# A change to a kernel

A Trainium2 kernel in raw Bass. Each change is traced through the code before it is run; then its result is given, and at the end why.

## The inputs

From the reference program:

~~~python
D_MODEL = 1024
BATCH = 1
SEQ = 256
DEPTH = 1
N_META = 16
EPS = 1e-6
MLA_HEADS = 8
Q_LORA = 384
KV_LORA = 256
QK_NOPE = 64
QK_ROPE = 32
V_DIM = 64
ROPE_BASE = 10000.0
Q_BLOCK = 128
LRU_WIDTH = D_MODEL
LRU_BLOCKS = 8
LRU_BW = LRU_WIDTH // LRU_BLOCKS
CONV_WIDTH = 4
LRU_C = 8.0
N_EXPERTS = 32
TOP_K = 4
D_FF = D_MODEL
SWIGLU_ALPHA = 1.702
SWIGLU_LIMIT = 7.0
EXPERT_BLOCK = 128
OFF_CQ = 0
OFF_CKV = OFF_CQ + Q_LORA
OFF_KR = OFF_CKV + KV_LORA
OFF_RX = OFF_KR + QK_ROPE
OFF_RG = OFF_RX + LRU_WIDTH
OFF_GATE = OFF_RG + LRU_WIDTH
D_IN = OFF_GATE + 2 * D_MODEL
kernel_name = 'hybrid_mla_rglru_moe_meta'
_drawn_inputs = setup_inputs
def setup_inputs(seed: int = 0) -> dict:
    key = jax.random.key(seed)
    ks = jax.random.split(key, 32)
    f32 = jnp.float32
    def nrm(k, shape, scale):
        return jax.random.normal(k, shape, f32) * scale
    def gain(k, shape):
        return 1.0 + 0.01 * jax.random.normal(k, shape, f32)
    L = DEPTH
    a0 = jax.random.uniform(ks[13], (L, LRU_WIDTH), f32, 0.9, 0.999)
    return {
        'x': nrm(ks[0], (BATCH, SEQ, D_MODEL), 1.0),
        'meta_tokens': nrm(ks[1], (N_META, D_MODEL), 1.0),
        'norm_mix_g': gain(ks[2], (L, D_MODEL)),
        'w_in': nrm(ks[3], (L, D_MODEL, D_IN), D_MODEL ** -0.5),
        'b_gate': nrm(ks[4], (L, 2 * D_MODEL), 0.02),
        'q_norm_g': gain(ks[5], (L, Q_LORA)),
        'w_uq': nrm(ks[6], (L, Q_LORA, MLA_HEADS * (QK_NOPE + QK_ROPE)), Q_LORA ** -0.5),
        'kv_norm_g': gain(ks[7], (L, KV_LORA)),
        'w_ukv': nrm(ks[8], (L, KV_LORA, MLA_HEADS * (QK_NOPE + V_DIM)), KV_LORA ** -0.5),
        'w_ao': nrm(ks[9], (L, MLA_HEADS * V_DIM, D_MODEL), (MLA_HEADS * V_DIM) ** -0.5),
        'conv_w': nrm(ks[10], (L, CONV_WIDTH, LRU_WIDTH), CONV_WIDTH ** -0.5),
        'conv_b': nrm(ks[11], (L, LRU_WIDTH), 0.02),
        'w_rg_a': nrm(ks[12], (L, LRU_BLOCKS, LRU_BW, LRU_BW), LRU_BW ** -0.5),
        'b_rg_a': nrm(ks[14], (L, LRU_WIDTH), 0.02),
        'w_rg_x': nrm(ks[15], (L, LRU_BLOCKS, LRU_BW, LRU_BW), LRU_BW ** -0.5),
        'b_rg_x': nrm(ks[16], (L, LRU_WIDTH), 0.02),
        'rg_lambda': jnp.log(a0) - jnp.log1p(-a0),
        'w_ro': nrm(ks[17], (L, LRU_WIDTH, D_MODEL), LRU_WIDTH ** -0.5),
        'w_out': nrm(ks[18], (L, D_MODEL, D_MODEL), D_MODEL ** -0.5),
        'norm_ffn_g': gain(ks[19], (L, D_MODEL)),
        'w_router': nrm(ks[20], (L, D_MODEL, N_EXPERTS), D_MODEL ** -0.5),
        'b_router': nrm(ks[21], (L, N_EXPERTS), 0.01),
        'w_up': nrm(ks[22], (L, N_EXPERTS, D_MODEL, 2 * D_FF), D_MODEL ** -0.5),
        'b_up': nrm(ks[23], (L, N_EXPERTS, 2 * D_FF), 0.02),
        'w_down': nrm(ks[24], (L, N_EXPERTS, D_FF, D_MODEL), D_FF ** -0.5),
        'b_down': nrm(ks[25], (L, N_EXPERTS, D_MODEL), 0.02),
        'norm_final_g': gain(ks[26], (D_MODEL,)),
    }
def setup_inputs(seed=0):
    import zlib
    import numpy as np
    out = dict(_drawn_inputs(seed))
    spreads = {}
    factors = {'b_gate': 3.245,
     'q_norm_g': 4.503,
     'kv_norm_g': 3.686,
     'b_rg_a': 33.802,
     'b_rg_x': 13.977,
     'b_up': 5.218,
     'b_down': 20.99,
     'norm_final_g': 176.431,
     'conv_b': 3.084,
     'norm_ffn_g': 3.097,
     'b_router': 4.33}
    for name, (base, spread) in spreads.items():
        noise = np.random.default_rng([zlib.crc32(name.encode()), seed]).standard_normal(out[name].shape)
        drawn = base * np.exp(spread * noise) if base else spread * noise
        out[name] = __import__('jax').numpy.asarray(drawn.astype(out[name].dtype))
    for name, factor in factors.items():
        out[name] = (out[name] * factor).astype(out[name].dtype)
    return out
~~~

## The kernel

This version passes the check below. Parts that the changes do not touch are left out, as marked.

~~~python
import math
from contextlib import ExitStack
import numpy as np
import concourse.bass as bass
from concourse import mybir
F32 = mybir.dt.float32
I32 = mybir.dt.int32
ALU = mybir.AluOpType
ACT = mybir.ActivationFunctionType
AX_X = mybir.AxisListType.X
P = 128
D = 1024
N_META = 16
SEQ = 256
T = SEQ + N_META
EPS = 1e-6
HEADS = 8
Q_LORA, KV_LORA = 384, 256
NOPE, ROPE, VD = 64, 32, 64
QD = NOPE + ROPE
# ... lines 21 to 23 left out
E = 32
TOP_K = 4
# ... lines 26 to 33 left out
KT = D // P
QT = Q_LORA // P
KVT = KV_LORA // P
TT = SEQ // P
SCALE = (NOPE + ROPE) ** -0.5
GELU_C = math.sqrt(2.0 / math.pi)
MASKED = -3.0e38
SLOTS = 16
SLOT = 2048
CAP = 64
BLOCKS = SEQ // CAP
UNROLL = 4
GROUPS = E // UNROLL
PER_EXPERT = 12
SPAN = 2
UNITS_E = PER_EXPERT // SPAN
NCOL = E * BLOCKS + UNROLL
# ... lines 51 to 58 left out
CA = {}
# ... lines 60 to 64 left out
CB = {}
_n = 0
for _name, _w in (("upper", 128), ("slot_id", 128), ("pick", NCOL), ("block_base", NCOL)):
    CB[_name] = (_n, _n + _w)
    _n += _w
NCB = _n
def constants():
    a = np.zeros((P, NCA), np.float32)
    a[:, slice(*CA["ident"])] = np.eye(P, dtype=np.float32)
    q, k = np.arange(P)[:, None], np.arange(P)[None, :]
    a[:, CA["mask"][0] + 144:CA["mask"][1]] = np.where(k <= q, 0.0, MASKED)
# ... lines 76 to 78 left out
    rot = np.zeros((ROPE, ROPE), np.float32)
    for r in range(half):
        rot[r + half, r] = -1.0
        rot[r, r + half] = 1.0
    a[NOPE:QD, slice(*CA["rot"])] = rot
    inv = (np.float32(ROPE_BASE) ** (-np.arange(0, ROPE, 2, dtype=np.float32) / np.float32(ROPE))).astype(np.float32)
    ang = np.arange(T, dtype=np.float32)[:, None] * inv[None, :]
    a[NOPE:QD, slice(*CA["cos"])] = np.tile(np.cos(ang).astype(np.float32).T, (2, 1))
    a[NOPE:QD, slice(*CA["sin"])] = np.tile(np.sin(ang).astype(np.float32).T, (2, 1))
    b = np.zeros((P, NCB), np.float32)
    b[:, slice(*CB["upper"])] = np.triu(np.ones((P, P), np.float32), 1)
    b[:, slice(*CB["slot_id"])] = np.arange(P) % CAP
    n = np.arange(NCOL)
    b[:, slice(*CB["pick"])] = (n[None, :] % E == np.arange(P)[:, None] % E)
    b[:, slice(*CB["block_base"])] = CAP * (n // E)
    return a, b
def mixer_loads():
    loads = [("in", 0, 256), ("in", 256, 256), ("in", 512, 160), ("in", OFF_RX, 256), ("in", OFF_RG, 256),
             ("uq", 0, 384), ("uq", 384, 384), ("ukv", 0, 1024), ("gates", 0, 2)]
    for p in range(1, 4):
        loads += [("in", OFF_RX + 256 * p, 256), ("in", OFF_RG + 256 * p, 256), ("gates", 2 * p, 2)]
    loads += [("in", OFF_GATE + D + 256 * p, 256) for p in range(4)]
# ... lines 101 to 108 left out
def load_width(kind, w):
    return {"in": KT * w, "ro": KT * w, "uq": QT * w, "ukv": KVT * w, "ao": 4 * w, "out": 2 * D, "gates": 4 * P}[kind]
def pack_mixer(g):
    packed = np.zeros((M0, P, SLOT), np.float32)
# ... lines 113 to 122 left out
def layer(nc, x_in, xT_in, vec_in, ca_in, cb_in, w_mix,
          norm_ffn_g, w_router, b_router, w_exp, b_up, b_down, norm_final_g, out):
    with ExitStack() as ctx:
        def sb(name, shape, dt=F32):
            return ctx.enter_context(nc.sbuf_tensor(name, shape, dt))
        def sem(name):
            return ctx.enter_context(nc.semaphore(name))
# ... lines 130 to 134 left out
        SPARE = 32
        work = sb("work", [P, WORK])
        ps = ctx.enter_context(nc.psum_tensor("ps", [P, 8, 512], F32))
        at = [0]
        def view(n, start=None):
            a = at[0] if start is None else start
            if start is None:
                at[0] += n
            assert a + n <= WORK, (a, n)
            return work[:, a:a + n]
# ... lines 145 to 171 left out
        sqq = view(QT * SEQ, rg_at + 4 * D - 768).rearrange("p (k t) -> p k t", k=QT)
# ... lines 173 to 182 left out
        UNIT = SPAN * SLOT
        LATE = SPARE + 4 * UNIT
        xn2 = view(TT * D, LATE).rearrange("p (i d) -> p i d", i=TT)
        sqx = xn2
        gfin = xn2[:, 0, :]
        X = view(TT * D, LATE + 2048).rearrange("p (i d) -> p i d", i=TT)
        hg = view(512, LATE + 2048)
        hl = view(512, LATE + 2560)
        sg = view(512, LATE + 3072)
        actT = view(512, LATE + 3584).rearrange("p (j t) -> p j t", j=4)
# ... lines 193 to 216 stand in the diff
        slot_id = ca[:, late_ca + 528:late_ca + 656]
        pick_e = ca[:, late_ca + 656:late_ca + 656 + NCOL]
        flag_i = sb("flag_i", [1, 1], I32)
        def ring_unit(j):
            s = (M0 + SPAN * j) % SLOTS
            return ring[:, s:s + SPAN, :].rearrange("p s n -> p (s n)")
        def spare_unit(j):
            return view(UNIT, SPARE + UNIT * j)
# ... lines 225 to 229 left out
        PAIR += [view(2 * UNIT, SPARE), ring[:, (M0 + 12) % SLOTS:(M0 + 12) % SLOTS + 4, :].rearrange("p s n -> p (s n)"),
                 view(2 * UNIT, SPARE + 2 * UNIT)]
        junk = RING[1][:, 0:D]
        fin = RING[0][:, 0:TT * D].rearrange("p (i d) -> p i d", i=TT)
        ident = ca[:, slice(*CA["ident"])]
        ones = ca[:, slice(*CA["ones"])]
        maskc = ca[:, slice(*CA["mask"])]
# ... lines 237 to 244 left out
        def col(n):
            a = sm_n[0]
            sm_n[0] += n
            assert sm_n[0] <= 160
            return small[:, a:a + n]
        hc2 = col(8)
        hc = col(8)
        nhc = col(8)
        hba = col(8)
        hbx = col(8)
        hbg = col(16)
        sp = col(32)
        dummy = col(1)
        epsc = col(1)
        mx = col(4)
        nmx = col(4)
# ... lines 261 to 270 stand in the diff
        ssh = col(4)
        rsf = col(2)
        slot_loaded = [sem(f"slot_loaded{s}") for s in range(SLOTS)]
        unit_loaded = [sem(f"unit{r}_loaded") for r in range(2 * UNITS_E)]
        pair_loaded = [sem(f"pair{q}_loaded") for q in range(UNITS_E)]
        weights_used = sem("weights_used")
        const_in, vec_in_s, x_in_s = (
            sem(n) for n in ("const_in", "vec_in_s", "x_in_s"))
        xT_in_s = [sem(f"xT_in{c}") for c in range(4)]
        moe_in, bdn_in, gfin_in = (
            sem(n) for n in ("moe_in", "bdn_in", "gfin_in"))
        dve_chain = sem("dve_chain")
        softplus_in, sp_exp, hc_ready, consts_set = (
            sem(n) for n in ("softplus_in", "sp_exp", "hc_ready", "consts_set"))
        xsq_act, xsq_dve, xsum_done, xstd_done, xn_ready = (
            sem(n) for n in ("xsq_act", "xsq_dve", "xsum_done", "xstd_done", "xn_ready"))
        rstd_ready, rstd_done, sel0_ready, logits_read = (
            sem(n) for n in ("rstd_ready", "rstd_done", "sel0_ready", "logits_read"))
        xs_read = sem("xs_read")
        proj_done, proj_read, lora_sq, lora_sum, lora_var = (
            sem(n) for n in ("proj_done", "proj_read", "lora_sq", "lora_sum", "lora_var"))
        lora_std, lora_ready, krot_done, qrot_done, rope_ready = (
            sem(n) for n in ("lora_std", "lora_ready", "krot_done", "qrot_done", "rope_ready"))
        scores_done, scores_read, rowmax_ready, exp_done, probs_ready = (
            sem(n) for n in ("scores_done", "scores_read", "rowmax_ready", "exp_done", "probs_ready"))
        probsT_done, probsT_ready, attn_done, attn_ready = (
            sem(n) for n in ("probsT_done", "probsT_ready", "attn_done", "attn_ready"))
        conv_ready, gelu_arg, gelu_tanh, gelu_free, lru_tanh = (
            sem(n) for n in ("conv_ready", "gelu_arg", "gelu_tanh", "gelu_free", "lru_tanh"))
        lru_arg, lru_sqrt, recurrence_done = (
            sem(n) for n in ("lru_arg", "lru_sqrt", "recurrence_done"))
        branch_done, branch_read, out_done, h_half, h_sumsq = (
            sem(n) for n in ("branch_done", "branch_read", "out_done", "h_half", "h_sumsq"))
        h_var, h_std, xn2_ready = (
# ... lines 305 to 312 stand in the diff
            sem(n) for n in ("gather_done", "xeT_ready", "seeded", "counts_read"))
        gpickT_done, gpickT_ready, hidden_read, glu_ready, sig_done = (
            sem(n) for n in ("gpickT_done", "gpickT_ready", "hidden_read", "glu_ready", "sig_done"))
        lin_ready, act_ready, actT_done, actT_ready, y_ready = (
            sem(n) for n in ("lin_ready", "act_ready", "actT_done", "actT_ready", "y_ready"))
        turn2_done, turn2_ready, y2_ready, last_scat = (
            sem(n) for n in ("turn2_done", "turn2_ready", "y2_ready", "last_scat"))
        f_sumsq, f_std, f_rs, gained, fin_dve, fin_act, out_stored = (
            sem(n) for n in ("f_sumsq", "f_std", "f_rs", "gained", "fin_dve", "fin_act", "out_stored"))
        more_done = sem("more_done")
# ... lines 323 to 342 left out
        def _(spe):
            for c in (0, 2):
                spe.dma_start(xT[:, 2 * c:2 * c + 2, :], xT_in[:, 2 * c:2 * c + 2, :]).then_inc(xT_in_s[c], 16)
            spe.dma_start(vec[:, :], vec_in[:, :]).then_inc(vec_in_s, 16)
            for n, (kind, a, w) in enumerate(LOADS):
                s = n % SLOTS
                if n >= SLOTS:
                    spe.wait_ge(weights_used, n - SLOTS + 1)
                used = load_width(kind, w)
                spe.dma_start(ring[:, s, 0:used], w_mix[n, :, 0:used]).then_inc(slot_loaded[s], 16)
                if n == 5:
                    for k in range(TT):
                        spe.dma_start(X[:, k, :], x_in[0, P * k:P * k + P, :]).then_inc(x_in_s, 16)
            def fetch(n, c):
                r = UNITS_E * (n % 2) + c
                spe.dma_start(RING[r], w_exp[n, c // 2, :, UNIT * (c % 2):UNIT * (c % 2) + UNIT]).then_inc(unit_loaded[r], 16)
            for c in range(6):
                spe.wait_ge(weights_used, M0 - SLOTS + SPAN * (c + 1))
                fetch(0, c)
            spe.wait_ge(proj_done, len(jobs))
            spe.wait_ge(attn_ready, NU)
            fetch(1, 0)
            fetch(1, 1)
            spe.wait_ge(branch_read, 16)
            fetch(1, 5)
# ... lines 368 to 374 stand in the diff
                spe.dma_start(RING[0][:, SLOT * h:SLOT * h + SLOT], w_exp[2, 0, :, SLOT * h:SLOT * h + SLOT])\
                   .then_inc(unit_loaded[0], 16)
            for n, c in [(2, c) for c in range(1, UNITS_E)] + [(3, c) for c in range(UNITS_E)]:
                spe.wait_ge(weights_used, M0 + PER_EXPERT * (n - 2) + SPAN * (c + 1))
                fetch(n, c)
            def fetch_pair(it, u, p):
                spe.dma_start(PAIR[3 * (u % 2) + p], w_exp[it * UNROLL + (u + 4), p, :, :])\
                   .then_inc(pair_loaded[3 * (u % 2) + p], 16)
            with spe.Fori(0, (E - 8) // UNROLL) as it:
                for u in range(UNROLL):
                    for p in range(3):
                        spe.wait_ge(weights_used, it * (UNROLL * PER_EXPERT) + (M0 + PER_EXPERT * (u + 2) + 4 * (p + 1)))
                        fetch_pair(it, u, p)
            for u in range(2):
                for p in range(3):
                    spe.wait_ge(weights_used, M0 + PER_EXPERT * (E - 6 + u) + 4 * (p + 1))
                    fetch_pair((E - 8) // UNROLL, u, p)
            for n, c in [(E - 2, c) for c in range(4)] + [(E - 1, c) for c in range(4)] + [(E - 2, 4), (E - 2, 5)]:
                spe.wait_ge(weights_used, M0 + PER_EXPERT * (n - 2) + SPAN * (c + 1))
                fetch(n, c)
            for t in range(4):
                spe.wait_ge(weights_used, M0 + PER_EXPERT * (E - 3) + KT + SPAN * (t // 2 + 1))
                spe.dma_start(RING[10 + t // 2][:, SLOT * (t % 2):SLOT * (t % 2) + SLOT],
                              w_exp[E - 1, 2, :, SLOT * t:SLOT * t + SLOT]).then_inc(slot_loaded[8 + t], 16)
            spe.wait_ge(flag_ready, 1)
            over = spe.value_load(flag_i[0:1, 0:1], min_val=0, max_val=1)
            with spe.If(over > 0):
                with spe.Fori(0, BLOCKS - 1) as j:
                    with spe.Fori(0, E) as e:
                        spe.wait_ge(weights_used, j * (E * PER_EXPERT) + e * PER_EXPERT + (M0 + E * PER_EXPERT))
# ... lines 405 to 407 left out
                spe.wait_ge(more_done, (BLOCKS - 1) * E + 1)
            spe.wait_ge(gather_done, E)
            spe.dma_start(gfin, norm_final_g.rearrange("(a d) -> a d", a=1).broadcast_to([P, D])).then_inc(gfin_in, 16)
            for i in range(TT):
                for c, ready in ((0, fin_dve), (1, fin_act)):
                    spe.wait_ge(ready, i + 1)
                    spe.dma_start(out[0, P * i:P * i + P, 512 * c:512 * c + 512], fin[:, i, 512 * c:512 * c + 512])\
                       .then_inc(out_stored, 16)
            spe.wait_ge(out_stored, 16 * 2 * TT)
        @block.tensor
        def _(pe):
# ... lines 419 to 644 left out
            for p in range(4):
                for i in (2 * p, 2 * p + 1):
                    project(("gr", i), OFF_GATE + D + P * i, P, N_META, T, last=(i % 2 == 1))
# ... lines 648 to 651 left out
            for g in range(2):
# ... lines 653 to 658 left out
                for i in range(4):
                    b = branch_begin()
                    for k in range(4):
                        ins = nc.tensor.matmul(ps[:, b, 0:SEQ], wv[:, k, P * i:P * i + P], oT[:, k, :],
                                               start=(k == 0), stop=(k == 3))
                        if k == 0:
# ... lines 665 to 685 stand in the diff
                for r in range(4):
                    n = load_at[("out", 2 * r)]
                    if i == 0:
                        wait_load(n)
                        if r == 3:
# ... lines 691 to 694 left out
                            ins = nc.tensor.matmul(ps[:, 2 * i + c, :], mT[:, 2 * r + k, P * i:P * i + P],
                                                   wv[:, k, 512 * c:512 * c + 512],
                                                   start=(r == 0 and k == 0), stop=(r == 3 and k == 1))
                            if i == 0 and k == 0 and c == 0:
                                settle(ins)
# ... lines 700 to 712 stand in the diff
                    nc.tensor.matmul(ps[CAP * c:CAP * c + CAP, b, :], sel[E * q:E * q + E, par, :],
                                     bup[E * q:E * q + E, :], start=True, stop=False)
# ... lines 715 to 727 stand in the diff
            nc.tensor.matmul(ps[:, 3, 0:E], ones, selm[:, 1, :], start=False, stop=True).then_inc(pos_done, 1)
            def gather(h):
                for j in range(4):
                    for i in range(TT):
                        ins = nc.tensor.matmul(ps[:, 3 - h, P * j:P * j + P], xn2[:, i, P * (4 * h + j):P * (4 * h + j) + P],
                                               pick[:, i, :, :], start=(i == 0), stop=(i == TT - 1))
                return ins
# ... lines 735 to 738 left out
            def scatter(i, rows, turned):
                for c in range(2):
                    ins = nc.tensor.matmul(ps[:, 4 + 2 * i + c, :], turned[CAP * c:CAP * c + CAP, i, :],
                                           rows[CAP * c:CAP * c + CAP, :], start=False, stop=True,
# ... lines 743 to 807 left out
            def odd(n, unit_of):
# ... lines 809 to 819 left out
                pe.wait_ge(pick_ready, n + 3)
                gather(0).then_inc(gather_done, 1)
                pe.wait_ge(gpickT_ready, n + 1)
                gather(1).then_inc(gather_done, 1)
                pe.wait_ge(hidden_read, n + 1)
                up_bias(0)
                pe.wait_ge(xeT_ready, n + 3)
# ... lines 827 to 843 stand in the diff
                        ins = nc.tensor.transpose(ps[:, 2, P * i:P * i + P], gate[:, i, 0:P], ident)
                    ins.then_inc(gateT_done, 1)
                if k == 6:
                    pe.wait_ge(y_ready, 1)
                    pe.wait_ge(bdn_in, 32)
                    for i in range(TT):
                        for c in range(2):
                            nc.tensor.matmul(ps[:, 4 + 2 * i + c, :], gpickT[CAP * c:CAP * c + E, i, :], y[CAP * c:CAP * c + E, :],
# ... lines 852 to 923 left out
            with pe.If(over > 0):
                with pe.Fori(0, BLOCKS - 1) as j:
                    with pe.Fori(0, E) as e:
# ... lines 927 to 930 left out
                        gather(1).then_inc(gather_done, 1)
# ... lines 932 to 945 left out
        def _(act):
# ... lines 947 to 951 left out
            for c in (0, 2):
                act.wait_ge(xT_in_s[c], 16)
                nc.scalar.activation(xsq[:, 2 * c:2 * c + 2, :], xT[:, 2 * c:2 * c + 2, :], ACT.Square).then_inc(xsq_act, 1)
            act.wait_ge(xsum_done, 1)
            nc.scalar.activation(rx_std, ps[:, 7, 0:T // 4], ACT.Sqrt, bias=epsc, scale=1.0 / D).then_inc(xstd_done, 1)
            act.wait_ge(softplus_in, 1)
            nc.scalar.activation(sp[:, 0:8], sp[:, 0:8], ACT.Exp, scale=-1.0).then_inc(sp_exp, 1)
# ... lines 959 to 1015 left out
            def attention_read(s):
                if s >= 2:
# ... lines 1018 to 1020 left out
                    nc.scalar.activation(oT[:, g, P * b:P * b + P], ps[:, 3, 0:P], ACT.Copy).then_inc(attn_ready, 1)
# ... lines 1022 to 1029 left out
            def attention_exp(s):
# ... lines 1031 to 1034 left out
                for c in range(2):
                    j = 2 * (s % 2) + c
                    ins = nc.scalar.activation(S[:, s % 2, c, 0:nk(b)], S[:, s % 2, c, 0:nk(b)], ACT.Exp, bias=nmx[:, j:j + 1],
                                               accum_out=sm[:, j:j + 1])
                ins.then_inc(exp_done, 1)
            def moe_loads(job):
# ... lines 1041 to 1044 left out
                if job == ("gr", 4):
                    act.dma_start(wr, w_router[0].rearrange("(k p) e -> p k e", p=P)).then_inc(moe_in, 16)
                if job == ("gr", 5):
                    act.dma_start(brt, b_router[0:1, :].broadcast_to([P, E])).then_inc(moe_in, 16)
                if job == ("gr", 6):
                    act.dma_start(upper, cb_in[:, slice(*CB["upper"])]).then_inc(moe_in, 16)
                if job == ("gr", 7):
                    act.dma_start(block_base, cb_in[:, slice(*CB["block_base"])]).then_inc(moe_in, 16)
                if job == ("ga", 0):
                    act.wait_ge(attn_ready, NU)
                    act.dma_start(gffn, norm_ffn_g[0:1, :].broadcast_to([P, D])).then_inc(moe_in, 16)
                if job == ("ga", 1):
                    act.dma_start(slot_id, cb_in[:, slice(*CB["slot_id"])]).then_inc(moe_in, 16)
                if job == ("ga", 2):
                    act.dma_start(pick_e, cb_in[:, slice(*CB["pick"])]).then_inc(moe_in, 16)
            def gelu(p):
                act.wait_ge(gelu_arg, p + 1)
                nc.scalar.activation(ug, ug, ACT.Tanh, scale=GELU_C).then_inc(gelu_tanh, 1)
            def decay(p):
# ... lines 1064 to 1066 left out
                for k in range(2):
                    i = 2 * p + k
                    nc.scalar.activation(av[:, k, :], tr[:, k, :], ACT.Exp, bias=hc[:, i:i + 1], scale=hc[:, i:i + 1])
                    nc.scalar.activation(th[:, k, :], tr[:, k, :], ACT.Tanh, bias=nhc[:, i:i + 1],
                                         scale=nhc[:, i:i + 1])
                    ins = nc.scalar.activation(tr[:, k, :], tr[:, k, :], ACT.Exp, bias=hc2[:, i:i + 1],
                                               scale=hc2[:, i:i + 1])
                ins.then_inc(lru_tanh, 1)
            def input_scale(p):
                act.wait_ge(lru_arg, p + 1)
                nc.scalar.activation(th, th, ACT.Sqrt, scale=0.25).then_inc(lru_sqrt, 1)
            for job in jobs:
                read(job)
                moe_loads(job)
                if job == ("rx", 1):
                    act.wait_ge(lora_var, 2)
                    nc.scalar.activation(rq, rq, ACT.Sqrt).then_inc(lora_std, 1)
                    nc.scalar.activation(rk, rk, ACT.Sqrt).then_inc(lora_std, 1)
# ... lines 1085 to 1087 left out
                    decay(job[1] // 2)
                    if job[1] > 1:
                        gelu(job[1] // 2)
                if job in step_after:
                    attention_read(step_after[job])
# ... lines 1093 to 1112 stand in the diff
                nc.scalar.activation(xeT[:, 4 * h:4 * h + 4, :], ps[:, 3 - h, :].rearrange("p (j t) -> p j t", j=4),
                                     ACT.Copy).then_inc(xeT_ready, 1)
            def read_route(turned, bank):
                return nc.scalar.activation(turned, ps[:, bank, 0:SEQ].rearrange("p (i t) -> p i t", i=TT), ACT.Copy)
            def read_act(n, turned, banks, o):
                for h in range(2):
                    act.wait_ge(actT_done, n * 2 + (h + 1))
                    nc.scalar.activation(turned[:, 2 * h:2 * h + 2, :],
# ... lines 1121 to 1134 stand in the diff
                act.wait_ge(glu_ready, n + 1)
                nc.scalar.activation(sg, hg, ACT.Sigmoid, scale=ALPHA).then_inc(sig_done, 1)
                act.wait_ge(gpickT_done, n + 1)
                read_route(gpickT, 2).then_inc(gpickT_ready, 1)
                read_act(n, actT, (3, 2), (0, 0))
                act.wait_ge(weights_used, n * PER_EXPERT + (M0 + PER_EXPERT))
                nc.scalar.activation(y, ps[:, 3, :], ACT.Copy).then_inc(y_ready, 1)
            def odd(n):
# ... lines 1143 to 1145 left out
                nc.scalar.activation(sg, hg, ACT.Sigmoid, scale=ALPHA).then_inc(sig_done, 1)
                for h in range(2):
                    act.wait_ge(gather_done, n + (h + 2))
                    read_gather(h)
                read_act(n, actT, (3, 2), (0, 0))
                act.wait_ge(weights_used, n * PER_EXPERT + (M0 + PER_EXPERT))
                nc.scalar.activation(y, ps[:, 3, :], ACT.Copy).then_inc(y_ready, 1)
# ... lines 1153 to 1162 left out
            nc.scalar.activation(sg, hg, ACT.Sigmoid, scale=ALPHA).then_inc(sig_done, 1)
# ... lines 1164 to 1167 left out
            nc.scalar.activation(sg, hg, ACT.Sigmoid, scale=ALPHA).then_inc(sig_done, 1)
# ... lines 1169 to 1172 left out
            nc.scalar.activation(y, ps[:, 3, :], ACT.Copy).then_inc(y_ready, 1)
            act.wait_ge(weights_used, M0 + E * PER_EXPERT)
            nc.scalar.activation(y2, ps[:, 1, :], ACT.Copy).then_inc(y2_ready, 1)
            with act.If(over > 0):
                with act.Fori(0, BLOCKS - 1) as j:
                    with act.Fori(0, E) as e:
                        n = j * E + e + E
                        act.wait_ge(gather_done, n + 1)
# ... lines 1181 to 1187 left out
                        nc.scalar.activation(sg, hg, ACT.Sigmoid, scale=ALPHA).then_inc(sig_done, 1)
                        read_act(n, actT, (3, 2), (0, 0))
                        act.wait_ge(weights_used, n * PER_EXPERT + (M0 + PER_EXPERT))
                        nc.scalar.activation(y, ps[:, 3, :], ACT.Copy).then_inc(y_ready, 1)
                act.wait_ge(more_done, (BLOCKS - 1) * E + 1)
            nc.scalar.activation(rs2[:, 0:1], rs2[:, 0:1], ACT.Sqrt)
            for i in range(TT):
# ... lines 1195 to 1197 left out
                nc.scalar.activation(junk.rearrange("p (c n) -> p c n", c=2), ps[:, 4 + 2 * i:6 + 2 * i, :], ACT.Square,
                                     accum_out=ssf[:, i:i + 1]).then_inc(f_sumsq, 1)
                act.wait_ge(f_sumsq, i + 1)
                nc.scalar.activation(rsf[:, i:i + 1], ssf[:, i:i + 1], ACT.Sqrt, bias=epsc, scale=1.0 / D).then_inc(f_std, 1)
# ... lines 1202 to 1207 left out
        def _(dve):
            chain = [0]
            def link(ins):
                chain[0] += 1
                ins.then_inc(dve_chain, 1)
                dve.wait_ge(dve_chain, chain[0])
# ... lines 1214 to 1216 left out
            V.memset(ones, 1.0).then_inc(consts_set, 1)
# ... lines 1218 to 1279 left out
            V.tensor_scalar(rq, ps[:, 4, 0:SEQ], 1.0 / Q_LORA, EPS, ALU.mult, ALU.add).then_inc(lora_var, 1)
            V.tensor_scalar(rk, ps[:, 5, 0:T], 1.0 / KV_LORA, EPS, ALU.mult, ALU.add).then_inc(lora_var, 1)
# ... lines 1282 to 1322 left out
            def gelu_end(p):
                dve.wait_ge(gelu_tanh, p + 1)
                V.scalar_tensor_tensor(out=gel[:, 2 * p:2 * p + 2, :], in0=ug, scalar=1.0, in1=xg,
                                       op0=ALU.add, op1=ALU.mult).then_inc(gelu_free, 1)
            def recur_arg(p):
# ... lines 1328 to 1330 left out
                V.scalar_tensor_tensor(out=th, in0=tr, scalar=1.0, in1=th, op0=ALU.add, op1=ALU.mult).then_inc(lru_arg, 1)
# ... lines 1332 to 1340 left out
            def softmax_in(s):
# ... lines 1342 to 1347 left out
                V.scalar_tensor_tensor(out=S[:, k, :, 0:w], in0=ps[:, 4:6, 0:w], scalar=SCALE,
                                       in1=maskc[:, T - w:T].rearrange("p (a t) -> p a t", a=1).broadcast_to([P, 2, w]),
                                       op0=ALU.mult, op1=ALU.add).then_inc(scores_read, 1)
# ... lines 1351 to 1369 left out
            def merge_rec(i):
                dve.wait_ge(proj_read, JOB[("gr", i)] + 1)
                dve.wait_ge(branch_done, i + 1)
                V.scalar_tensor_tensor(out=mT[:, i, :], in0=mT[:, i, :], scalar=1.0, in1=ps[:, (7, 3)[i % 2], 0:SEQ],
                                       op0=ALU.add, op1=ALU.mult).then_inc(branch_read, 1)
            def merge_attn(i):
# ... lines 1376 to 1379 left out
                V.tensor_tensor(mT[:, i, :], mT[:, i, :], ta[:, i % 4, :], ALU.add).then_inc(branch_read, 1)
# ... lines 1381 to 1403 left out
            def pick_tokens(n):
                at_slot = slot_id.rearrange("p (i u t) -> p i u t", i=1, u=2).broadcast_to([P, TT, 2, CAP])
                wanted = posm[:, :, bass.ds(n, 2)].rearrange("p i (u t) -> p i u t", t=1).broadcast_to([P, TT, 2, CAP])
                return V.tensor_tensor(pick, at_slot, wanted, ALU.is_equal)
            def route(n):
                for i in range(TT):
                    ins = V.tensor_scalar(gpick[:, i, :], slot_id, posm[:, i, bass.ds(n, 1)], gate[:, i, bass.ds(n, 1)],
                                          ALU.is_equal, ALU.mult)
                return ins
            def select(n, par):
                return V.tensor_scalar(sel[:, par, :], ones[:, 0:CAP], pick_e[:, bass.ds(n, 1)], None, ALU.mult)
# ... lines 1415 to 1427 stand in the diff
                if i == 0:
                    dve.wait_ge(out_done, 1)
                else:
                    dve.wait_ge(weights_used, M0)
                for c in range(2):
                    xi = X[:, i, 512 * c:512 * c + 512]
                    ins = V.scalar_tensor_tensor(out=xi, in0=ps[:, 2 * i + c, :], scalar=0.5, in1=xi,
                                                 op0=ALU.mult, op1=ALU.add)
                    ins.then_inc(h_half, 1)
                if i == 0:
                    dve.wait_ge(moe_in, 16 * 11)
                    g8 = vec[:, VEC_AT["norm_ffn_g"]:VEC_AT["norm_ffn_g"] + KT].rearrange("p (k a) -> p k a", a=1)
# ... lines 1440 to 1485 stand in the diff
            link(V.reciprocal(esum, esum))
            for i in range(TT):
                for j in range(BLOCKS + 1):
                    w = min(E, NCOL - E * j)
                    ins = V.tensor_scalar(gate[:, i, E * j:E * j + w], lg[:, i, 0:w], esum[:, i:i + 1], None, ALU.mult)
            ins.then_inc(gate_ready, 1)
            dve.wait_ge(gate_ready, 1)
            route(0)
            select(1, 1).then_inc(route_ready, 1)
            dve.wait_ge(counts_read, 1)
            link(V.tensor_reduce(cmax[:, 0:1], counts, AX_X, ALU.max))
            link(V.tensor_scalar(cmax[:, 1:2], cmax[:, 0:1], CAP + 0.5, None, ALU.is_gt))
            V.tensor_copy(flag_i[0:1, 0:1], cmax[0:1, 1:2]).then_inc(flag_ready, 1)
            def activation(n, used):
                dve.wait_ge(weights_used, used)
                V.tensor_scalar(hg, ps[:, 0, :], LIMIT, None, ALU.min).then_inc(glu_ready, 1)
                V.tensor_scalar(hl, ps[:, 1, :], LIMIT, -LIMIT, ALU.min, ALU.max).then_inc(hidden_read, 1)
                dve.wait_ge(hidden_read, n + 1)
                V.scalar_tensor_tensor(out=hl, in0=hl, scalar=1.0, in1=hg, op0=ALU.add, op1=ALU.mult)\
                 .then_inc(lin_ready, 1)
                dve.wait_ge(lin_ready, n + 1)
                dve.wait_ge(sig_done, n + 1)
                V.tensor_tensor(hl, hl, sg, ALU.mult).then_inc(act_ready, 1)
            def even(n):
                dve.wait_ge(gather_done, n + 2)
                pick_tokens(n + 2).then_inc(pick_ready, 2)
# ... lines 1512 to 1520 left out
            dve.wait_ge(gather_done, 2)
            pick_tokens(2).then_inc(pick_ready, 2)
# ... lines 1523 to 1591 left out
~~~

## The check

Each version is built for the chip and then run in the instruction-level simulator with its race detector on. The run must end, and the outputs must be finite and agree with the reference within bounds. A version can fail by a data race, a semaphore race, a deadlock, NaN or inf, wrong values, a read of memory that it has not written, or a refusal by the build. The simulator fills memory that was never written with NaN and refuses most reads of bytes that still belong to an earlier tile.

## Change 1, to the kernel above

~~~diff
--- before.py
+++ after.py
@@ -193,24 +193,27 @@
         y = view(512, LATE + 3584)
         bup = view(512, LATE + 4096)
         sel = view(2 * CAP, LATE + 4608).rearrange("p (b t) -> p b t", b=2)
+        selm = view(TT * E, LATE + 4608 + CAP).rearrange("p (i e) -> p i e", i=TT)
         xeT = view(KT * P, LATE + 4736).rearrange("p (k t) -> p k t", k=KT)
         hT = view(KT * P, LATE + 4736).rearrange("p (k t) -> p k t", k=KT)
         actT2 = view(512, LATE + 4736).rearrange("p (j t) -> p j t", j=4)
         gpickT = view(TT * P, LATE + 5760).rearrange("p (i t) -> p i t", i=TT)
         wr = view(KT * E, LATE + 5760).rearrange("p (k e) -> p k e", k=KT)
-        tmp = view(6 * E, LATE + 5760).rearrange("p (k e) -> p k e", k=6)
-        selm = view(TT * E, LATE + 5952).rearrange("p (i e) -> p i e", i=TT)
+        rank = view(TT * E, LATE + 5760).rearrange("p (i e) -> p i e", i=TT)
         pick = view(TT * P, LATE + 6016).rearrange("p (i u t) -> p i u t", i=TT, u=2)
         upper = view(P, LATE + 6016)
+        logT = view(P, LATE + 6144)
         gpick = view(TT * P, LATE + 6272).rearrange("p (i t) -> p i t", i=TT)
-        lg = view(TT * E, LATE + 6272).rearrange("p (i e) -> p i e", i=TT)
-        brt = view(E, LATE + 6336)
-        block_base = view(NCOL, LATE + 6368)
+        lgs = view(TT * (TOP_K + E), LATE + 6272).rearrange("p (i e) -> p i e", i=TT)
+        lg = lgs[:, :, TOP_K:]
+        brt = view(E, LATE + 6344)
+        block_base = view(NCOL, LATE + 6376)
         assert LATE + 6528 <= WORK
         counts = view(E, 0)
         y2 = hg
         gpickT2 = view(TT * P, LATE + 3072).rearrange("p (i t) -> p i t", i=TT)
         gffn = view(D, SPARE + 2 * UNIT)
+        topless = view(TT * (TOP_K + E), SPARE + 2 * UNIT + D).rearrange("p (i e) -> p i e", i=TT)
         late_ca = CA["mask"][0]
         posm = ca[:, late_ca:late_ca + TT * NCOL].rearrange("p (i n) -> p i n", i=TT)
         gate = ca[:, late_ca + 264:late_ca + 264 + TT * NCOL].rearrange("p (i n) -> p i n", i=TT)
@@ -261,10 +264,11 @@
         sm = col(4)
         rsm = col(4)
         ss2 = col(2)
+        ss2h = col(1)
+        ssb = col(1)
         rs2 = col(2)
         top8 = col(16)
         nm1 = col(2)
-        ngt = col(2)
         esum = col(2)
         cmax = col(2)
         ssf = col(2)
@@ -305,8 +309,8 @@
             sem(n) for n in ("h_var", "h_std", "xn2_ready"))
         wr_ready, hT_done, hT_ready, hT_ready2, logits_done = (
             sem(n) for n in ("wr_ready", "hT_done", "hT_ready", "hT_ready2", "logits_done"))
-        mask_ready, gexp_done, pos_done, pos_done_read, gate_ready = (
-            sem(n) for n in ("mask_ready", "gexp_done", "pos_done", "pos_done_read", "gate_ready"))
+        mask_ready, gexp_done, pos_done, logT_done, logT_ready, gate_ready = (
+            sem(n) for n in ("mask_ready", "gexp_done", "pos_done", "logT_done", "logT_ready", "gate_ready"))
         gateT_done, flag_ready, pick_ready, route_ready = (
             sem(n) for n in ("gateT_done", "flag_ready", "pick_ready", "route_ready"))
         gather_done, xeT_ready, seeded, counts_read = (
@@ -368,7 +372,7 @@
             for c in (2, 3):
                 spe.wait_ge(weights_used, M0 - SLOTS + SPAN * (c + 5))
                 fetch(1, c)
-            spe.wait_ge(xn2_ready, TT)
+            spe.wait_ge(xn2_ready, TT + 1)
             fetch(1, 4)
             for h in range(SPAN):
                 spe.wait_ge(weights_used, M0 + h + 1)
@@ -665,21 +669,23 @@
                             settle(ins)
                     ins.then_inc(branch_done, 1)
                 owed[0] += 1
-            def turn_h(i):
-                for k in range(KT):
-                    if k % 4 == 0:
-                        pe.wait_ge(h_half, 2 * i + k // 4 + 1)
-                    ins = nc.tensor.transpose(ps[:, 4 + 2 * i + k // 4, P * (k % 4):P * (k % 4) + P],
+            def turn_h(i, c):
+                pe.wait_ge(h_half, 2 * i + c + 1)
+                for k in range(4 * c, 4 * c + 4):
+                    ins = nc.tensor.transpose(ps[:, 4 + 2 * i + c, P * (k % 4):P * (k % 4) + P],
                                               X[:, i, P * k:P * k + P], ident)
-                    if k % 4 == 3:
-                        ins.then_inc(hT_done, 1)
+                ins.then_inc(hT_done, 1)
             def router(i):
                 pe.wait_ge(hT_ready, i + 1)
                 for k in range(KT):
                     if k == 4:
                         pe.wait_ge(hT_ready2, i + 1)
-                    ins = nc.tensor.matmul(ps[:, i, 0:E], hT[:, k, :], wr[:, k, :], start=(k == 0), stop=(k == KT - 1))
-                ins.then_inc(logits_done, 1)
+                    q = E * (k % 4)
+                    ins = nc.tensor.matmul(ps[q:q + E, 0, 0:P], wr[:, k, :], hT[:, k, :], start=(k < 4), stop=(k >= 4))
+                ins.then_inc(logT_done, 1)
+            def fold(i):
+                pe.wait_ge(logT_ready, i + 1)
+                nc.tensor.matmul(ps[:, 1, E * i:E * i + E], logT, pick_e[:, 0:E], start=True, stop=True).then_inc(logits_done, 1)
             pe.wait_ge(proj_read, len(jobs))
             pe.wait_ge(branch_read, 15)
             for i in range(TT):
@@ -700,13 +706,15 @@
                     if i == 1:
                         ins.then_inc(weights_used, 1)
                         if r == 2:
-                            turn_h(0)
+                            turn_h(0, 0)
+                            turn_h(0, 1)
                 if i == 0:
                     ins.then_inc(out_done, 1)
             pe.wait_ge(wr_ready, 1)
             router(0)
-            turn_h(1)
-            router(1)
+            turn_h(1, 0)
+            fold(0)
+            turn_h(1, 1)
             def up_bias(par):
                 for q in range(4):
                     c, b = q % 2, q // 2
@@ -715,13 +723,15 @@
             def seed(i, c):
                 return nc.tensor.matmul(ps[:, 4 + 2 * i + c, :], ident, X[:, i, 512 * c:512 * c + 512], start=True, stop=True)
             seed(0, 0)
+            router(1)
+            fold(1)
             pe.wait_ge(sel0_ready, 1)
             pe.wait_ge(logits_read, 1)
             up_bias(0)
-            seed(0, 1)
             pe.wait_ge(mask_ready, 1)
             nc.tensor.matmul(ps[:, 2, 0:E], upper, selm[:, 0, :], start=True, stop=True)
             nc.tensor.matmul(ps[:, 2, E:2 * E], ones, selm[:, 0, :], start=True, stop=False, skip_group_check=True)
+            pe.wait_ge(mask_ready, 2)
             nc.tensor.matmul(ps[:, 2, E:2 * E], upper, selm[:, 1, :], start=False, stop=True, skip_group_check=True)\
               .then_inc(pos_done, 1)
             nc.tensor.matmul(ps[:, 3, 0:E], ones, selm[:, 0, :], start=True, stop=False)
@@ -827,17 +837,22 @@
                 pe.wait_ge(act_ready, n + 1)
                 turn_act()
                 down(n, unit_of)
-            seed(1, 0)
             pe.wait_ge(xn2_ready, TT)
             pe.wait_ge(pick_ready, 2)
             pe.wait_ge(counts_read, 1)
             gather(0).then_inc(gather_done, 1)
-            gather(1).then_inc(gather_done, 1)
             seed(1, 1).then_inc(seeded, 1)
             def first_start(k):
                 if k % 4 == 0:
                     pe.wait_ge(xeT_ready, k // 4 + 1)
             def first_between(k):
+                if k == 1:
+                    pe.wait_ge(xn2_ready, TT + 1)
+                    gather(1).then_inc(gather_done, 1)
+                if k == 2:
+                    seed(0, 1)
+                if k == 3:
+                    seed(1, 0)
                 if k == 4:
                     pe.wait_ge(gate_ready, 1)
                     for i in range(TT):
@@ -1093,20 +1108,29 @@
                     attention_exp(step_after[job])
                 if (job[0] == "rx" and job[1] % 2 == 0 and job[1] > 1) or job == ("gr", 0):
                     input_scale(3 if job[0] == "gr" else job[1] // 2 - 1)
-            for i in range(TT):
-                act.wait_ge(h_half, 2 * i + 2)
-                if i == 0:
-                    nc.scalar.activation(sqx[:, i, :], X[:, i, :], ACT.Square, accum_out=ss2[:, i:i + 1])\
-                      .then_inc(h_sumsq, 1)
+            def read_hT(i):
                 act.wait_ge(hT_done, 2 * i + 1)
                 nc.scalar.activation(hT[:, 0:4, :], ps[:, 4 + 2 * i, :].rearrange("p (k t) -> p k t", k=4),
                                      ACT.Copy).then_inc(hT_ready, 1)
-                if i == 1:
-                    nc.scalar.activation(sqx[:, i, :], X[:, i, :], ACT.Square, accum_out=ss2[:, i:i + 1])\
-                      .then_inc(h_sumsq, 1)
-                act.wait_ge(h_var, i + 1)
-                nc.scalar.activation(rs2[:, i:i + 1], ss2[:, i:i + 1], ACT.Sqrt).then_inc(h_std, 1)
-            act.wait_ge(mask_ready, 1)
+            def read_logT(i):
+                act.wait_ge(logT_done, i + 1)
+                nc.scalar.activation(logT, ps[:, 0, 0:P], ACT.Copy).then_inc(logT_ready, 1)
+            act.wait_ge(h_half, 2)
+            nc.scalar.activation(sqx[:, 0, :], X[:, 0, :], ACT.Square, accum_out=ss2[:, 0:1]).then_inc(h_sumsq, 1)
+            read_hT(0)
+            act.wait_ge(h_var, 1)
+            nc.scalar.activation(rs2[:, 0:1], ss2[:, 0:1], ACT.Sqrt).then_inc(h_std, 1)
+            read_logT(0)
+            act.wait_ge(h_half, 3)
+            nc.scalar.activation(sqx[:, 1, 0:512], X[:, 1, 0:512], ACT.Square, accum_out=ss2[:, 1:2]).then_inc(h_sumsq, 1)
+            read_hT(1)
+            act.wait_ge(h_half, 4)
+            nc.scalar.activation(sqx[:, 1, 512:1024], X[:, 1, 512:1024], ACT.Square, accum_out=ss2h).then_inc(h_sumsq, 1)
+            act.wait_ge(h_sumsq, 3)
+            act.wait_ge(h_var, 2)
+            nc.scalar.activation(rs2[:, 1:2], ss2h, ACT.Sqrt, bias=ssb, scale=1.0 / D).then_inc(h_std, 1)
+            read_logT(1)
+            act.wait_ge(mask_ready, TT)
             for i in range(TT):
                 nc.scalar.activation(lg[:, i, :], lg[:, i, :], ACT.Exp, bias=nm1[:, i:i + 1]).then_inc(gexp_done, 1)
             def read_gather(h):
@@ -1121,14 +1145,15 @@
                                          ps[:, banks[h], o[h]:o[h] + 256].rearrange("p (j t) -> p j t", j=2), ACT.Copy)                      .then_inc(actT_ready, 1)
             act.wait_ge(pos_done, 2)
             nc.scalar.activation(counts, ps[:, 3, 0:E], ACT.Copy).then_inc(counts_read, 1)
-            for h in range(2):
-                act.wait_ge(gather_done, h + 1)
-                read_gather(h)
+            act.wait_ge(gather_done, 1)
+            read_gather(0)
             act.wait_ge(seeded, 1)
-            act.wait_ge(xn2_ready, TT)
+            act.wait_ge(xn2_ready, TT + 1)
             act.wait_ge(hT_done, 2 * TT)
             for c in range(2):
                 act.dma_start(y[CAP * c:CAP * c + E, :], b_down[0, :, 512 * c:512 * c + 512]).then_inc(bdn_in, 16)
+            act.wait_ge(gather_done, 2)
+            read_gather(1)
             act.wait_ge(gateT_done, 1)
             read_route(gpickT, 2).then_inc(y_ready, 1)
             def even(n):
@@ -1415,13 +1440,16 @@
             t8 = top8.rearrange("p (i k) -> p i k", i=TT)
             def logits(i):
                 dve.wait_ge(logits_done, i + 1)
-                link(V.scalar_tensor_tensor(out=lg[:, i, :], in0=ps[:, i, 0:E], scalar=rs2[:, i:i + 1], in1=brt,
+                link(V.scalar_tensor_tensor(out=lg[:, i, :], in0=ps[:, 1, E * i:E * i + E], scalar=rs2[:, i:i + 1], in1=brt,
                                             op0=ALU.mult, op1=ALU.add))
                 if i == 1:
                     dve.sem_inc(logits_read, 1)
-                return V.max(t8[:, i, :], lg[:, i, :])
-            def normed(i):
-                V.scalar_tensor_tensor(out=xn2[:, i, :], in0=X[:, i, :], scalar=rs2[:, i:i + 1], in1=gffn,
+                link(V.max(t8[:, i, :], lgs[:, i, :]))
+            def choose(i):
+                link(V.match_replace(topless[:, i, :], t8[:, i, :], lgs[:, i, :], MASKED))
+                V.tensor_tensor(selm[:, i, :], topless[:, i, TOP_K:], lg[:, i, :], ALU.not_equal).then_inc(mask_ready, 1)
+            def normed(i, lo, hi):
+                V.scalar_tensor_tensor(out=xn2[:, i, lo:hi], in0=X[:, i, lo:hi], scalar=rs2[:, i:i + 1], in1=gffn[:, lo:hi],
                                        op0=ALU.mult, op1=ALU.mult).then_inc(xn2_ready, 1)
             dve.wait_ge(x_in_s, 16 * TT)
             for i in range(TT):
@@ -1440,46 +1468,39 @@
                     V.tensor_tensor(wr, wr, g8.broadcast_to([P, KT, E]), ALU.mult).then_inc(wr_ready, 1)
                     V.tensor_scalar(sel[:, 0, :], ones[:, 0:CAP], pick_e[:, 0:1], None, ALU.mult)\
                      .then_inc(sel0_ready, 1)
-                if i == 0:
-                    dve.wait_ge(h_sumsq, i + 1)
-                    V.tensor_scalar(ss2[:, i:i + 1], ss2[:, i:i + 1], 1.0 / D, EPS, ALU.mult, ALU.add).then_inc(h_var, 1)
+                    V.memset(lgs[:, :, 0:TOP_K], -MASKED)
+                    dve.wait_ge(h_sumsq, 1)
+                    V.tensor_scalar(ss2[:, 0:1], ss2[:, 0:1], 1.0 / D, EPS, ALU.mult, ALU.add).then_inc(h_var, 1)
+                else:
+                    dve.wait_ge(h_sumsq, 2)
+                    V.tensor_scalar(ssb, ss2[:, 1:2], 1.0 / D, EPS, ALU.mult, ALU.add).then_inc(h_var, 1)
+                    logits(0)
                 dve.wait_ge(hT_done, 2 * i + 2)
                 V.tensor_copy(hT[:, 4:8, :], ps[:, 5 + 2 * i, :].rearrange("p (k t) -> p k t", k=4))\
                  .then_inc(hT_ready2, 1)
                 if i == 1:
-                    logits(0)
-                    dve.wait_ge(h_sumsq, i + 1)
-                    V.tensor_scalar(ss2[:, i:i + 1], ss2[:, i:i + 1], 1.0 / D, EPS, ALU.mult, ALU.add).then_inc(h_var, 1)
+                    choose(0)
                 dve.wait_ge(h_std, i + 1)
                 link(V.reciprocal(rs2[:, i:i + 1], rs2[:, i:i + 1]))
-                if i == 0:
-                    normed(0)
-            ins = logits(1)
-            link(ins)
-            V.tensor_scalar(nm1.rearrange("p (i k) -> p i k", k=1), t8[:, :, 0:1], -1.0, None, ALU.mult)
-            k4 = t8[:, :, TOP_K - 1:TOP_K].broadcast_to([P, TT, E])
-            gt, eq, rank = (tmp[:, 2 * q:2 * q + 2, :] for q in range(3))
-            V.tensor_tensor(eq, lg, k4, ALU.is_equal)
-            link(V.tensor_tensor(gt, lg, k4, ALU.is_gt))
-            link(V.tensor_reduce(ngt, gt, AX_X, ALU.add))
-            for i in range(TT):
-                ins = V.tensor_tensor_scan(rank[:, i, :], ones[:, 0:E], eq[:, i, :], ngt[:, i:i + 1], ALU.mult, ALU.add)
-            link(ins)
-            link(V.scalar_tensor_tensor(out=eq, in0=rank, scalar=TOP_K + 0.5, in1=eq, op0=ALU.is_lt, op1=ALU.mult))
-            V.tensor_tensor(selm, gt, eq, ALU.add).then_inc(mask_ready, 1)
-            normed(1)
-            dve.wait_ge(mask_ready, 1)
+                normed(i, 0, D if i == 0 else 512)
+            logits(1)
+            V.tensor_scalar(nm1.rearrange("p (i k) -> p i k", k=1), t8[:, :, TOP_K:TOP_K + 1], -1.0, None, ALU.mult)
+            choose(1)
+            normed(1, 512, D)
+            dve.wait_ge(mask_ready, TT)
             dve.wait_ge(pos_done, 1)
             link(V.scalar_tensor_tensor(out=rank, in0=ps[:, 2, 0:TT * E].rearrange("p (i e) -> p i e", i=TT), scalar=1.0,
                                         in1=selm, op0=ALU.add, op1=ALU.mult))
+            V.scalar_tensor_tensor(out=pick, in0=slot_id.rearrange("p (i u t) -> p i u t", i=1, u=2).broadcast_to([P, TT, 2, CAP]),
+                                   scalar=1.0,
+                                   in1=rank[:, :, 0:2].rearrange("p i (u t) -> p i u t", t=1).broadcast_to([P, TT, 2, CAP]),
+                                   op0=ALU.add, op1=ALU.is_equal).then_inc(pick_ready, 2)
             for j in range(BLOCKS + 1):
                 w = min(E, NCOL - E * j)
                 bb = block_base[:, E * j:E * j + w].rearrange("p (a n) -> p a n", a=1).broadcast_to([P, TT, w])
                 ins = V.scalar_tensor_tensor(out=posm[:, :, E * j:E * j + w], in0=rank[:, :, 0:w], scalar=-1.0,
                                              in1=bb, op0=ALU.add, op1=ALU.subtract)
-                if j == 0:
-                    link(ins)
-                    pick_tokens(0).then_inc(pick_ready, 2)
+            link(ins)
             dve.wait_ge(gexp_done, TT)
             link(V.tensor_tensor(lg, lg, selm, ALU.mult))
             link(V.tensor_reduce(esum, lg, AX_X, ALU.add))
~~~

### Trace

1. Hunks in order.
 - Views: `selm` moves to LATE+4608+CAP. `rank` replaces `tmp` at LATE+5760. `logT` sits at LATE+6144. `lgs` is 72 wide at LATE+6272 with `lg` as its tail. `brt` and `block_base` shift by 8. `topless` sits after `gffn`.
 - Columns: `ss2h` and `ssb` in, `ngt` out. Semaphores: `logT_done` and `logT_ready` in, `pos_done_read` out.
 - SP: `fetch(1, 4)` waits `xn2_ready` 3.
 - PE: `turn_h` is split by half. `router` writes four quadrants of bank 0, and `fold` sums them into bank 1. `router(1)`/`fold(1)` follow `seed(0, 0)`. There is a second `mask_ready` wait. `gather(1)`, `seed(0, 1)` and `seed(1, 0)` move into `first_between`.
 - ACT: split square for i=1, `read_logT`, `mask_ready` TT, and `read_gather(1)` after the `b_down` DMAs.
 - DVE: sentinels plus `match_replace` choose the top four, `normed` is split, and `pick` comes from `rank`.

2. Extents. NCOL = 32*4+4 = 132. `lgs` covers 6272..6344, `brt` 6344..6376 and `block_base` 6376..6508, all under 6528 (offsets from LATE). `logT` covers 6144..6272, clear of `upper` (6016..6144). It lies under `pick` (6016..6272), which DVE writes after `pos_done` 1. PE issues that matmul after `fold(1)`, and MATMULs complete in program order, so this closes.

3. Does the quadrant router compute the logits? k=0..3 have `start=(k < 4)` at partitions 0, 32, 64, 96, and k=4..7 add to the same quadrants. The Trainium skill's PSUM page says `first_mm` clears the bank only on the quadrants written, so the four groups are independent. `fold` contracts 128 partitions with `pick_e[:, 0:E]`, which is 1 where n%32 == p%32. The four partials are summed with tokens on the output partitions. Correct.

4. Bank 0 and 1 traffic. `router(0)` comes after `turn_h(0, 1)`, which waited for `h_half` 2, so DVE has left banks 0 and 1. `router(1)` follows `fold(0)`, which waited `logT_ready` 1, so ACT has left bank 0. Can `fold(1)` meet `logits(0)` reading bank 1? `router(1)` waits `hT_ready2` 2, which DVE raises after the linked `logits(0)`. Closed. `up_bias(0)` waits `logits_read`, raised after the linked read in `logits(1)`.

5. Deadlock walk.
 - PE: `router(0)`, then `turn_h(1, 0)` on `h_half` 3, `fold(0)` on `logT_ready` 1, and `turn_h(1, 1)` on `h_half` 4.
 - ACT: square 0, `hT_ready` 1, `h_std` 1, `read_logT(0)`, half square (`h_sumsq` 2), `read_hT(1)` on `hT_done` 3, then `h_sumsq` 3.
 - DVE: both halves for i=1, `h_sumsq` 2, `h_var` 2, `logits(0)`, `hT_done` 4, `h_std` 2.
 Each wait is met by something earlier in its own or another stream. The sum is sqrt(ss2h/D + ss2/D + EPS), right; `ss2h` is covered by `h_sumsq` 3 and `ssb` by `h_var` 2.

6. hT reuse. ACT rewrites `hT[:, 0:4]` after `hT_done` 3 and DVE rewrites the rest after 4. Both increments come from PE instructions behind `router(0)`. Closed.

7. Top four. `memset(lgs[:, :, 0:TOP_K], -MASKED)` places four 3e38 values. `V.max` then returns four sentinels and the four largest logits. `match_replace` replaces those eight, and `not_equal` marks exactly the four chosen. `nm1` takes index TOP_K, the true maximum. `rank` = (pos+1)*selm, and `pick` tests slot+1 == rank, so an unchosen token (0) never matches. Values hold. The `memset` is followed by linked DVE instructions, so it has completed before `V.max`.

8. Gathers. `gather(0)` reads columns 0..511 of both token tiles. `xn2_ready` 2 covers `normed(0)` and the lower half of tile 1. `gather(1)` waits for 3. It overwrites bank 2, whose `rank` read precedes `pick_ready`. ACT waits `seeded` before `gather_done` 2. `seeded` follows `gather(0)` directly and PE's k=0 needs from ACT only `xeT_ready` 1, so no cycle forms.

9. Late seeds. `seed(0, 1)` reads `X[:, 0, 512:]` (= `hl`) at k=2, and `seed(1, 0)` reads `X[:, 1, 0:512]` (= `sg`) at k=3. Those buffers are rewritten by the activation stage behind a `weights_used` wait whose first value is left out; the printed helper has that wait first. `y` is `X[:, 1, 512:]`; its DMA waits both `seeded`, raised by `seed(1, 1)`, and `xn2_ready` 3. Closed as far as printed.

10. `topless` lies in the same spare unit as `gffn`. `fetch(1, 4)` waits for `xn2_ready` 3, raised by an instruction behind `choose(1)`. The earlier owner of those bytes is left out.

11. New home of `selm`: 4608+64 = 4672 to 4736. `sel` is `view(2 * CAP, LATE + 4608)` with b=2, t=64, so `sel[:, 1, :]` is 4672..4736, exactly the same bytes. `sel[:, 0, :]` is clear. Who writes `sel[:, 1, :]` first? DVE: `select(1, 1).then_inc(route_ready, 1)`, after `route(0)`.

12. Which reads must end before it? DVE's own last read, `V.tensor_tensor(lg, lg, selm, ALU.mult)`, is linked. PE has five reads. Three feed bank 2, and the last of those raises `pos_done` to 1. Two more feed bank 3: `ones, selm[:, 0, :]`, then `ones, selm[:, 1, :]` with `.then_inc(pos_done, 1)`, making 2.

13. Is `select(1, 1)` behind `pos_done` 2? DVE's waits from `choose(1)` on are `mask_ready` 2, `pos_done` 1, `dve_chain` links, `gexp_done` 2 and `gate_ready` 1. `gate_ready` is DVE's own increment. `gexp_done` comes from ACT's Exp pair, issued after `mask_ready` and before `act.wait_ge(pos_done, 2)`. So it carries nothing about bank 3. `dve.wait_ge(counts_read, 1)`, which would carry it, stands after `select(1, 1)`. The stretch from `link(V.reciprocal(esum, esum))` to that wait is printed whole.

14. Could `pos_done` 1 cover them? It marks completion of an earlier PE instruction; the two bank 3 matmuls come later in the queue. About a dozen DVE instructions separate the events, so the bytes would usually be read in time, but duration is not an order. The Trainium skill's overview calls unsynced concurrent access to the same memory a real hazard. Before the change `selm` lay at LATE+5952, away from `sel`, so this pair is new.

15. Weighing. The logic, values, banks and waits elsewhere hold. One write-after-read pair has no order: PE reads `selm` for bank 3 while DVE writes `sel[:, 1, :]` to the same bytes. Values would probably still come out right, so the race detector should report it first. The remaining chance of a pass lies in a detector that looks only at overlap in time. Forecast: a data race.

Verdict before the run: it fails with a data race (chance of passing: 24 in 100).

### Result

The version was refused by the build.

~~~text
AssertionError: scalar_tensor_tensor: in1 lowers to [[22944, 128], [32, 2], [1, 2], [0, 64]], which has 3 free dimensions of more than one element; the compiler back end takes at most two besides the partition dimension (contiguous dimensions merge: slice or rearrange the operand so that they do, or issue one scalar_tensor_tensor per outer index) (the compiler back end: "ScalarTensorTensor instruction requires 2D or 3D inputs")
  line 1610, in kernel: layer(nc, *args)
  line 1232, in layer: @block.vector
  line 1494, in _: V.scalar_tensor_tensor(out=pick, in0=slot_id.rearrange("p (i u t) -> p i u t", i=1, u=2).broadcast_to([P, TT, 2, CAP]),
~~~

## Trying a fix

Line 1494 is the new `scalar_tensor_tensor` into `pick`. Its `in1`, `rank[:, :, 0:2]` broadcast over `CAP`, has the partition pair [22944, 128] and three free pairs: [32, 2] for token tiles, [1, 2] for experts, [0, 64] for slots. Two of 32 columns are taken, so [32, 2] and [1, 2] cannot merge; the limit is two. The old `pick_tokens(0)` used `tensor_tensor`. One instruction per tile leaves two free dimensions and keeps `pick` coming from `rank`; the last one carries the increment of 2. The other printed `scalar_tensor_tensor` operands fit. Steps 11 to 14 also found a race that this refusal hid: `select(1, 1)` overwrites `selm` without an order after PE's bank 3 reads. Waiting `counts_read` before it supplies that order, since ACT counts after `pos_done` 2.

~~~diff
--- before.py
+++ after.py
@@ -1492,8 +1492,9 @@
             link(V.scalar_tensor_tensor(out=rank, in0=ps[:, 2, 0:TT * E].rearrange("p (i e) -> p i e", i=TT), scalar=1.0,
                                         in1=selm, op0=ALU.add, op1=ALU.mult))
-            V.scalar_tensor_tensor(out=pick, in0=slot_id.rearrange("p (i u t) -> p i u t", i=1, u=2).broadcast_to([P, TT, 2, CAP]),
-                                   scalar=1.0,
-                                   in1=rank[:, :, 0:2].rearrange("p i (u t) -> p i u t", t=1).broadcast_to([P, TT, 2, CAP]),
-                                   op0=ALU.add, op1=ALU.is_equal).then_inc(pick_ready, 2)
+            for i in range(TT):
+                ins = V.scalar_tensor_tensor(out=pick[:, i, :, :], in0=slot_id.rearrange("p (u t) -> p u t", u=2), scalar=1.0,
+                                             in1=rank[:, i, 0:2].rearrange("p (u t) -> p u t", t=1).broadcast_to([P, 2, CAP]),
+                                             op0=ALU.add, op1=ALU.is_equal)
+            ins.then_inc(pick_ready, 2)
             for j in range(BLOCKS + 1):
                 w = min(E, NCOL - E * j)
@@ -1513,6 +1514,6 @@
             dve.wait_ge(gate_ready, 1)
             route(0)
+            dve.wait_ge(counts_read, 1)
             select(1, 1).then_inc(route_ready, 1)
-            dve.wait_ge(counts_read, 1)
             link(V.tensor_reduce(cmax[:, 0:1], counts, AX_X, ALU.max))
             link(V.tensor_scalar(cmax[:, 1:2], cmax[:, 0:1], CAP + 0.5, None, ALU.is_gt))
~~~

Each `in1` now has [1, 2] and [0, 64], within the limit, and `pick_ready` still totals 2 after both halves. The moved wait closes the `selm` pair and adds no cycle, because ACT reaches `counts_read` through `pos_done` 2, which needs nothing from `select` or `route_ready`. What remains is the code that the build had not yet reached and the earlier owners of `topless`, `selm` and `logT`, whose lines are left out. A pass is likely. Chance of passing: 77 in 100.

The patched version passed the check.

The run confirms that the patched version builds and passes the check; it was not run on a chip. The two hunks were tested together, so the need for the moved wait is not proven by a run. The patch cures the fault. It gives up the single `pick` instruction, and `select(1, 1)` can no longer overlap ACT's copy of `counts`. Waiting for `pos_done` 2 at that place would also order the bytes.

## Why change 1 failed

The rule comes from the message: a `scalar_tensor_tensor` operand may keep at most two free dimensions after contiguous ones have merged. A step of 0 does not continue a step of 1, so broadcasting a pair of columns costs a dimension that no merge recovers. Before the change `pick_tokens(0)` built `pick` with a `tensor_tensor`, and the `scalar_tensor_tensor` instructions around it stayed within the limit.

On a chip. The build refuses this version, so no program exists and nothing reaches a chip.

The trace in hindsight. The gap is in step 7. What it says of the values holds, but it read `pick` only for its value (`pick` tests slot+1 == rank) and took for granted that the instruction could carry the operand. It never wrote out the strides. The printed `pick_tokens` gives `wanted` a like three-dimensional broadcast, but to `V.tensor_tensor`. The change moved that shape to another instruction, whose limit needed its own check.

Step 14 miscounts. From the `rank` instruction through `route(0)` DVE issues 22: rank, pick, five `posm`, three for `lg` and `esum`, ten for `gate`, two for `route(0)`. That is not "about a dozen".

The missing order in steps 11 to 13 stands in the printed code. The build stopped first, so no run shows whether the detector reports it. The patched version does not have it, because there `dve.wait_ge(counts_read, 1)` stands before `select(1, 1)`.

To carry over. For each operand of a new or changed `scalar_tensor_tensor`, broadcast or not, write the step and count per dimension, merge contiguous ones, and check that at most two free dimensions of more than one element remain. A shape that `tensor_tensor` accepted still needs this check.
